# A change to a kernel

A Trainium2 kernel in raw Bass. Each change is traced through the code before it is run; then its result is given, and at the end why.

## The inputs

From the reference program:

~~~python
D_MODEL = 1024
BATCH = 1
SEQ = 512
DEPTH = 1
CHUNK = 64
Q_BLOCK = 128
N_MEM = 256
MIX_WIDTH = D_MODEL
FOX_WIDTH = MIX_WIDTH // 2
HGRN_WIDTH = MIX_WIDTH - FOX_WIDTH
FOX_HEAD_DIM = 64
FOX_HEADS = FOX_WIDTH // FOX_HEAD_DIM
HGRN_KEY_DIM = 128
HGRN_HEADS = HGRN_WIDTH // HGRN_KEY_DIM
HGRN_VAL_DIM = HGRN_WIDTH // HGRN_HEADS
X_HEADS = 4
X_HEAD_DIM = D_MODEL // X_HEADS
D_FF = 4 * D_MODEL
EPS = 1e-6
SPLITS = (FOX_WIDTH, FOX_WIDTH, FOX_WIDTH, FOX_HEADS, HGRN_WIDTH, HGRN_WIDTH, HGRN_WIDTH, HGRN_WIDTH)
IN_COLS = sum(SPLITS)
DEPTH_2 = 2
GRID_W = 64
POOL_WINDOWS = (2, 4, 8, 16)
N_POOL_GROUPS = 4
POOL_GROUP_DIM = D_MODEL // 8
POOL_DIM = N_POOL_GROUPS * POOL_GROUP_DIM
ATT_HEADS = 8
ATT_KV_HEADS = 2
ATT_HEAD_DIM = D_MODEL // 16
ATT_Q_DIM = ATT_HEADS * ATT_HEAD_DIM
ATT_KV_DIM = ATT_KV_HEADS * ATT_HEAD_DIM
ROPE_THETA = 10000.0
EVEN_IN_DIM = POOL_DIM + ATT_Q_DIM + 2 * ATT_KV_DIM
EVEN_MIX_DIM = POOL_DIM + ATT_Q_DIM
MLSTM_HEADS = 8
CONV_K = 5
def setup_inputs(seed=0):
    out = dict(first_inputs(seed))
    for name, value in second_inputs(seed + 1).items():
        if name != "x":
            out[name + "_2"] = value
    return out
def setup_inputs(seed=0):
    import zlib
    import numpy as np
    out = dict(_drawn_inputs(seed))
    spreads = {}
    factors = {'norm_mix_g': 3.332,
     'hgrn_lb_logits': 8.0,
     'hgrn_norm_g': 6.187,
     'norm_x_g': 8.0,
     'norm_mem_g': 8.0,
     'norm_ff_g': 2.985,
     'ev_b_pool_2': 6.106,
     'ev_q_gain_2': 8.0,
     'ev_k_gain_2': 8.0,
     'od_conv_b_2': 25.502}
    for name, (base, spread) in spreads.items():
        noise = np.random.default_rng([zlib.crc32(name.encode()), seed]).standard_normal(out[name].shape)
        drawn = base * np.exp(spread * noise) if base else spread * noise
        out[name] = __import__('jax').numpy.asarray(drawn.astype(out[name].dtype))
    for name, factor in factors.items():
        out[name] = (out[name] * factor).astype(out[name].dtype)
    return out
~~~

## The kernel

This version passes the check below. Parts that the changes do not touch are left out, as marked.

~~~python
from contextlib import ExitStack
import numpy as np
import concourse.bass as bass
from concourse import mybir
F32 = mybir.dt.float32
F32R = mybir.dt.float32r
BF16 = mybir.dt.bfloat16
U32 = mybir.dt.uint32
ALU = mybir.AluOpType
ACT = mybir.ActivationFunctionType
AX = mybir.AxisListType.X
P = 128
D = 1024
S = 512
KC = D // P
TB = S // P
M_MEM = 256
EPS = 1e-6
# ... lines 19 to 35 left out
def plan():
    units = []
    def add(w, k0, kc, c0, cols, blocks=2):
# ... lines 39 to 49 left out
    for c0 in range(0, D, UC):
        add("w_out", 0, KC, c0, UC)
    stage("xkv")
    for c0 in range(0, 2 * D, UC):
        add("w_xkv", 0, KC, c0, UC)
    stage("xq")
    for c0 in range(0, D, UC):
        add("w_xq", 0, KC, c0, UC)
    stage("xo")
    for c0 in range(0, D, UC):
        add("w_xo", 0, KC, c0, UC)
    stage("ff1")
    for g in range(FF1 // D):
        for c0 in range(g * D, (g + 1) * D, UC):
            add("w1", 0, KC, c0, UC)
        for c0 in range(0, D, UC):
# ... lines 66 to 70 left out
    for c0 in range(0, D, UC):
        add("ev_w_out_2", 0, KC, c0, UC)
    for layer in range(2):
        if layer == 1:
            stage("od_in")
            for c0 in range(0, D, UC):
                add("od_w_in_2", 0, KC, c0, UC)
            add("od_w_in_2", 0, KC, 3104 - P, P, 1)
            for c0 in (*range(2 * D, 3 * D, UC), *range(D, 2 * D, UC)):
                add("od_w_in_2", 0, KC, c0, UC)
            stage("od_out")
            for c0 in range(0, D, UC):
                add("od_w_out_2", 0, KC, c0, UC)
        stage(f"ff2_{layer}")
        for g0 in range(0, FF2, D):
            for c0 in range(g0, min(g0 + D, FF2), UC):
                add(f"ffn_w1_2.{layer}", 0, KC, c0, UC)
                add(f"ffn_w3_2.{layer}", 0, KC, c0, UC)
            for c0 in range(0, D, UC):
                add(f"ffn_w2_2.{layer}", g0 // P, min(g0 + D, FF2) // P - g0 // P, c0, UC)
# ... lines 91 to 119 left out
NORMS = {n: i for i, n in enumerate(("mix", "x", "ff1", "ev", "ff2_0", "od", "ff2_1"))}
SQ0 = {n: 8 * (i - 1) + (8 if i > NORMS["ev"] else 0) for n, i in NORMS.items() if i}
# ... lines 122 to 147 left out
def bass_block_pair(nc, a, out):
# ... lines 149 to 161 left out
    hnL = place("hnL", [P, KC, S], F32R)[0]
    uH, UHOFF = place("uH", [P, KC, S], F32R)
    uL, ULOFF = place("uL", [P, KC, S], F32R)
    cst = place("cst", [P, N_CONST, P], F32)[0]
    identb = place("identb", [P, P], BF16)[0]
    causalb = place("causalb", [P, P], BF16)[0]
    cols = place("cols", [P, P], F32)[0]
    adab = place("adab", [P, 96], F32)[0]
    mod = place("mod", [P, 96], F32)[0]
    modp = place("modp", [P, 96], F32)[0]
    small = place("small", [P, 192], F32)[0]
    T, TOFF = [], []
    for i in range(2):
        t, o = place(f"T{i}", [P, S], F32)
        T.append(t)
        TOFF.append(o)
    R, ROFF = [], []
    for i in range(2):
        t, o = place(f"R{i}", [P, S], F32)
        R.append(t)
        ROFF.append(o)
    sq, SQOFF = [], []
    for i in range(2):
        t, o = place(f"sq{i}", [P, S], F32)
        sq.append(t)
        SQOFF.append(o)
    ssum, SSOFF = place("ssum", [P, S], F32)
    gsum, GSOFF = place("gsum", [P, S], F32)
    AR = top[0]
    assert BASE + AR + 57600 <= 229344, AR
    ident = cst[:, C_IDENT, :]
    ones = cst[:, C_ONES, :]
    eps = small[:, 0:1]
    nmax = small[:, 4:8]
    rsum = small[:, 8:12]
    rinv = small[:, 12:16]
    lb = small[:, 16:20]
    omlb = small[:, 20:24]
    lbt = small[:, 24:40]
    condc = small[:, 40:48]
    fbias = small[:, 48:49]
    gbias = small[:, 49:50]
    mstat = small[:, 56:64]
    mden = small[:, 64:72]
    hstat = small[:, 72:104]
    hrs = small[:, 104:136]
    nmraw = small[:, 136:140]
    warm = small[:, 140:141]
    root = small[:, 168:172]
    rootinv = small[:, 150:154]
# ... lines 212 to 217 stand in the diff
    vrow = place("vrow", [P, P], F32, AR + 16384)[0]
    brow = place("brow", [P, P], F32, AR + 16896)[0]
    fv = place("fv", [P, TB, 512], F32, AR + 16384)[0]
    gq = place("gq", [P, HG_H, S], F32, AR + 24576)[0]
    gk = place("gk", [P, HG_H, S], F32, AR + 32768)[0]
    gi = place("gi", [P, TB, 512], F32, AR + 40960)[0]
    gg = place("gg", [P, HG_H, S], F32, AR + 49152)[0]
    pr = [place(f"pr{i}", [P, S], F32, HN + (26624 if i == 3 else 2048 * i))[0] for i in range(PR_RING)]
    pT = [place(f"pT{i}", [P, TB, S], F32, HN + 6144 + 8192 * i)[0] for i in range(2)]
    fpr = R + [ssum, gsum]
    fpT = place("fpT", [P, 20 * P], F32, ULOFF + 6144)[0]
    qe = [place(f"qe{o}", [P, S], F32R, AR + 2048 * o)[0] for o in range(4)]
    qd = [place(f"qd{o}", [P, S], F32R, AR + 8192 + 2048 * o)[0] for o in range(4)]
    ke = [place(f"ke{o}", [P, S], F32R, UHOFF + 2048 * o)[0] for o in range(4)]
    kdd = [place(f"kdd{o}", [P, S], F32R, SQOFF[0] if o == 3 else ULOFF + 2048 * o)[0] for o in range(4)]
    kl = [place(f"kl{o}", [P, S], F32R, SQOFF[1] if o == 3 else AR + 40960 + 2048 * o)[0] for o in range(4)]
    fbc = T
    frows = nc.dram_tensor("frows", [FOX_H, S], F32, kind="Internal").ap()
    fz = place("fz", [FOX_H, S], F32, TOFF[0])[0]
    frow = [place(f"frow{i}", [FOX_H, S], F32, o)[0] for i, o in enumerate((ROFF[1], ROFF[0], TOFF[1]))]
    gb = place("gb", [P, HG_H, S], F32, UHOFF + 8192)[0]
    lnf = gb
    lvl = place("lvl", [P, 8, P], F32, AR + 8192)[0]
    ho = place("ho", [P, HG_H, S], F32, AR + 12288)[0]
    dd = [place(f"dd{i}", [P, 8, S], F32, HN + 16384 * i)[0] for i in range(2)]
    at_ = [place(f"at{i}", [P, TB, P], F32, SQOFF[i])[0] for i in range(2)]
    qb = place("qb", [P, S], F32, ULOFF + 8192)[0]
    kd = place("kd", [P, S], F32, ULOFF + 10240)[0]
    ed = place("ed", [P, S], F32, ULOFF + 12288)[0]
    kdT = place("kdT", [P, 3, P], F32, TOFF[1])[0]
    st = place("st", [P, 3, P], F32, TOFF[0])[0]
    lnH = [place(f"lnH{i}", [P, TB, P], F32R, o)[0] for i, o in enumerate((ROFF[0], SSOFF))]
    lnL = [place(f"lnL{i}", [P, TB, P], F32R, o)[0] for i, o in enumerate((ROFF[1], GSOFF))]
    hraw = place("hraw", [P, 9, P], F32, AR + 8192)[0]
    hsum = place("hsum", [P, 9, P], F32R, AR)[0]
    memH = place("memH", [P, KC, M_MEM], F32R, AR)[0]
    memL = place("memL", [P, KC, M_MEM], F32R, AR + 8192)[0]
    mtok = place("mtok", [P, 2, D], F32, AR + 49152)[0]
    xk = place("xk", [P, KC, M_MEM], F32, AR + 16384)[0]
    xv = place("xv", [P, 2, D], F32, AR + 24576)[0]
    xq = place("xq", [P, KC, S], F32, AR + 32768)[0]
    mdump = place("mdump", [P, D], F32, HN)[0]
    xdump = place("xdump", [P, D], F32, AR + 20480)[0]
    mT = [place(f"mT{i}", [P, M_MEM], F32, ROFF[i])[0] for i in range(2)]
    adaw = [place(f"adaw{i}", [P, KC, UC], F32, AR + 8192 * i)[0] for i in range(ADA_RING)]
    adacc = [place(f"adacc{i}", [P, UC], F32, AR + 8192 * ADA_RING + 1024 * i)[0] for i in range(2)]
    pu = place("pu", [P, 4, S + 24], F32, AR)[0]
    evq = place("evq", [P, 5, S], F32, AR + 8704)[0]
    evv = place("evv", [P, TB, P], F32, AR + 18944)[0]
    evf = R[0]
# ... lines 268 to 279 left out
    hs = place("hs", [P, TB, D], F32, AR)[0]
    vx = place("vx", [P, TB, ML_H, ML_V + 1], F32, AR + 16512)[0]
    mo = place("mo", [P, TB, D], F32, AR + 33024)[0]
    hgain = place("hgain", [P, D], F32, AR + 49408)[0]
# ... lines 284 to 289 left out
            offset = [AR + 57088, ULOFF + 15360, AR + 55552, AR + 53504]
        wt.append([place(f"wt{i}{j}", [P, (TB - j if i % 2 == 0 else j + 1) * P], F32, offset[j])[0] for j in range(TB)])
    cy = place("cy", [P, KC, S], F32, UHOFF)[0]
    hsq = T
    grow = place("grow", [P, S], F32, TOFF[0])[0]
    irow = place("irow", [64, S], F32, TOFF[1])[0]
    lrow = place("lrow", [64, S], F32, ROFF[0])[0]
    Frow = place("Frow", [64, S], F32, ROFF[1])[0]
    Mrow = place("Mrow", [64, S], F32, SQOFF[0])[0]
    erow = place("erow", [64, S], F32, SQOFF[1])[0]
    bcr = R + sq
    mrows = nc.dram_tensor("mrows", [64, S], F32, kind="Internal").ap()
    ccol = place("ccol", [P, TB, 64], F32, SSOFF)[0]
    ecol = place("ecol", [P, TB, 64], F32, GSOFF)[0]
    otok = place("otok", [P, TB, D], F32, AR)[0]
    def early(x, L):
        return x.rearrange("p (n t) -> p n t", t=2 * L)[:, :, 0:L]
    def late(x, L):
        return x.rearrange("p (n t) -> p n t", t=2 * L)[:, :, L:2 * L]
    with ExitStack() as ctx:
        ps = [ctx.enter_context(nc.psum_tensor(f"ps{i}", [P, S], F32)) for i in range(8)]
        def sem(name):
            return ctx.enter_context(nc.semaphore(name))
        raw_in = [sem(f"raw_in{i}") for i in range(2)]
        w_hi, w_lo = sem("w_hi"), sem("w_lo")
        blk_done = sem("blk_done")
        blk_taken = sem("blk_taken")
        op_t, op_hi, op_lo = sem("op_t"), sem("op_hi"), sem("op_lo")
        sq_done, sq_added, sum_done, root_done, inv_done, bc_done = (
            sem("sq_done"), sem("sq_added"), sem("sum_done"), sem("root_done"), sem("inv_done"), sem("bc_done"))
        cst_in, x_in, vec_in, vec_tr, vec_cols = sem("cst_in"), [sem(f"x_in{i}") for i in range(TB)], sem("vec_in"), sem("vec_tr"), sem("vec_cols")
        x_tr, x_cols = sem("x_tr"), sem("x_cols")
        setup, setup_d = sem("setup"), sem("setup_d")
        dstep = sem("dstep")
        astep = sem("astep")
        gstep = sem("gstep")
        sc_done, mx_done, ex_done, pn_done, tp_done, pt_done, pv_done = (
            sem("sc_done"), sem("mx_done"), sem("ex_done"), sem("pn_done"), sem("tp_done"), sem("pt_done"), sem("pv_done"))
        f_hi = sem("f_hi")
        f_l, f_rows, f_out, f_bc = sem("f_l"), sem("f_rows"), sem("f_out"), [sem(f"f_bc{i}") for i in range(2)]
        lvl_in = sem("lvl_in")
        h_act, h_fk, h_ln = sem("h_act"), sem("h_fk"), sem("h_ln")
        h_in, h_cast, h_lt, h_lh, h_ll, h_x = sem("h_in"), sem("h_cast"), sem("h_lt"), sem("h_lh"), sem("h_ll"), sem("h_x")
        h_e, h_q, h_k, h_pl, h_at = sem("h_e"), sem("h_q"), sem("h_k"), sem("h_pl"), sem("h_at")
        h_qb, h_kd, h_kt, h_kts, h_sp, h_st, h_o, h_os = (
            sem("h_qb"), sem("h_kd"), sem("h_kt"), sem("h_kts"), sem("h_sp"), sem("h_st"), sem("h_o"), sem("h_os"))
        h_sq, h_sum, h_rs, h_inv, h_bc = sem("h_sq"), sem("h_sum"), sem("h_rs"), sem("h_inv"), sem("h_bc")
        mem_in, m_root, m_n, m_tr, m_t = sem("mem_in"), sem("m_root"), sem("m_n"), sem("m_tr"), sem("m_t")
        ada_in = [sem(f"ada_in{i}") for i in range(ADA_RING)]
        ada_step = sem("ada_step")
# ... lines 340 to 345 stand in the diff
        g_qh, g_ql, g_kl = sem("g_qh"), sem("g_ql"), sem("g_kl")
        p_done, p_mm = sem("p_done"), sem("p_mm")
        gain_in, c_pad, c_y, c_silu, o_sig = sem("gain_in"), sem("c_pad"), sem("c_y"), sem("c_silu"), sem("o_sig")
        r_g, r_sel, r_i, r_abs, r_ln, r_rows, r_em, r_tr, r_cols = (
            sem("r_g"), sem("r_sel"), sem("r_i"), sem("r_abs"), sem("r_ln"), sem("r_rows"), sem("r_em"), sem("r_tr"), sem("r_cols"))
        mrow_out, bc_in = sem("mrow_out"), [sem(f"bc_in{i}") for i in range(BC_RING)]
        l_qk, l_w, l_a, l_wm, l_o, l_h = sem("l_qk"), sem("l_w"), sem("l_a"), sem("l_wm"), sem("l_o"), sem("l_h")
        n_sq, n_sum, n_rs, n_inv, n_h, n_tr, n_g = (
            sem("n_sq"), sem("n_sum"), sem("n_rs"), sem("n_inv"), sem("n_h"), sem("n_tr"), sem("n_g"))
        o_tr, o_cp, o_out = sem("o_tr"), sem("o_cp"), sem("o_out")
        block = ctx.enter_context(nc.Block())
        def weight_view(name):
            if "." in name:
                name, layer = name.split(".")
                w = a[name][int(layer)]
            else:
                w = a[name][0]
            return w.rearrange("(k p) n -> p k n", p=P)
        @block.sync
        def _(sp):
            def load(n, value=None, src=None):
                w, k0, kc, c0, c, _ = UNITS[n]
                if n >= 2:
                    sp.wait_ge(w_lo, halves((n if value is None else value) - 1))
                if src is None:
                    src = weight_view(w)[:, k0:k0 + kc, c0:c0 + c]
                sp.dma_start(raw[n % 2][:, 0:kc, 0:c], src).then_inc(raw_in[n % 2], 16)
            def loads(first, last):
                for n in range(first, last):
                    load(n)
            sp.dma_start(cst[:], a["const"].rearrange("c p m -> p c m")).then_inc(cst_in, 16)
            rows = [("norm_mix_g", V_MIX, 8), ("norm_x_g", V_X, 8), ("norm_mem_g", V_MEM, 8), ("norm_ff_g", V_FF, 8),
                    ("final_norm_g", V_FINAL, 8), ("hgrn_lb_logits", V_LB, 8), ("hgrn_norm_g", V_HG, 1), ("c_2", V_C, 8),
                    ("ev_b_pool_2", V_BPOOL, 4), ("ev_pool_scale_2", V_SPOOL, 4), ("od_conv_w_2", V_CW, 40),
                    ("od_conv_b_2", V_CB, 8)]
            for tb in range(TB):
                sp.dma_start(xtok[:, tb, :], a["x"][0, tb * P:(tb + 1) * P, :]).then_inc(x_in[tb], 16)
            for name, r0, count in rows:
                src = a[name]
                nd = len(src.shape)
                flat = {1: "a -> a", 2: "a b -> (a b)", 3: "a b c -> (a b c)"}[nd]
                src = src if nd == 1 else src.rearrange(flat)
                sp.dma_start(vrow[r0:r0 + count, :], src.rearrange("(r m) -> r m", m=P)).then_inc(vec_in, 16)
            for name, r0 in (("ev_q_gain_2", V_QG), ("ev_k_gain_2", V_KG)):
                for half in range(2):
                    sp.dma_start(vrow[r0:r0 + 1, half * 64:half * 64 + 64], a[name][0:1, :]).then_inc(vec_in, 16)
            sp.dma_start(brow[0:96, :], a["ada_b_2"].rearrange("l (r m) -> (l r) m", m=P)).then_inc(vec_in, 16)
            sp.dma_start(fbias[0:8, :], a["fox_f_bias"].rearrange("a b -> b a")).then_inc(vec_in, 16)
            sp.dma_start(gbias[96:128, :], a["od_gate_b_2"].rearrange("a b -> b a")).then_inc(vec_in, 16)
            def gates_everywhere(h):
# ... lines 396 to 426 left out
            with sp.Fori(0, 3) as i:
                for u in range(8):
                    if u < 4:
                        load(n0 + u, i * 8 + (n0 + u), w1v[:, :, bass.ds(i * D + u * UC, UC)])
# ... lines 431 to 441 left out
            def gated_ffn(layer):
                n0 = AT[f"ff2_{layer}"][0]
                w1v, w3v, w2v = (weight_view(f"ffn_w{j}_2.{layer}") for j in (1, 3, 2))
                with sp.Fori(0, 2) as i:
                    for u in range(12):
                        if u < 8:
                            src = (w1v, w3v)[u % 2][:, :, bass.ds(i * D + (u // 2) * UC, UC)]
# ... lines 449 to 458 left out
            sp.dma_start(hgain[:], a["od_head_gain_2"].rearrange("o h v -> o (h v)").to_broadcast([P, D])).then_inc(gain_in, 16)
# ... lines 460 to 480 left out
        def _(pool):
# ... lines 482 to 490 left out
            def second_low(name, n, value=None):
                pool.wait_ge(inv_done, NORMS[name] + 1)
# ... lines 493 to 516 left out
            pool.wait_ge(e_inv, 1)
# ... lines 518 to 582 left out
        def _(act):
            acts = [0]
            def chain(ins):
                acts[0] += 1
                ins.then_inc(astep, 1)
                act.wait_ge(astep, acts[0])
# ... lines 589 to 596 left out
            def squares(name, b, js, gain=None):
                for j in js:
                    act.wait_ge(blk_taken, TAKEN[b + j + 1])
                    for g in range(1 if gain is None else 2):
# ... lines 601 to 604 left out
                        elif NORMS[name] >= 2:
                            act.wait_ge(sum_done, NORMS[name] - 1)
                        scale = gain(j) if g else 1.0
                        nc.scalar.activation(sq[q % 2][:], xT[:, j, :], ACT.Square, scale=scale).then_inc(sq_done, 1)
            def highs_and_squares(n, name, b, first=0, gain=None):
# ... lines 610 to 614 left out
                nc.scalar.activation(warm, eps, ACT.Sqrt)
            def roots(name):
                act.wait_ge(sum_done, NORMS[name])
                act.wait_ge(inv_done, NORMS[name])
                nc.scalar.activation(root, ps[6][:, 0:4], ACT.Sqrt, bias=eps, scale=1.0 / D).then_inc(root_done, 1)
# ... lines 620 to 733 left out
            for tb in range(TB):
                act.wait_ge(x_in[tb], 16)
                chain(nc.scalar.activation(xdump[:], xtok[:, tb, :], ACT.Square, accum_out=msq[:, tb:tb + 1]))
            nc.scalar.activation(root, msq, ACT.Sqrt, bias=eps, scale=1.0 / D).then_inc(root_done, 1)
# ... lines 738 to 784 left out
            nc.scalar.activation(warm, eps, ACT.Sqrt)
            act.wait_ge(h_sum, HG_H)
            nc.scalar.activation(hstat[:, 0:16], ps[4][:, 0:16], ACT.Sqrt, bias=eps, scale=1.0 / P).then_inc(h_rs, 1)
# ... lines 788 to 791 left out
            act.wait_ge(mem_in, 32)
            for mb in range(2):
                chain(nc.scalar.activation(mdump[:], mtok[:, mb, :], ACT.Square, accum_out=mstat[:, mb:mb + 1]))
            nc.scalar.activation(mstat[:, 4:6], mstat[:, 0:2], ACT.Sqrt, bias=eps, scale=1.0 / D).then_inc(m_root, 1)
            high(n + 2)
            for half in range(2):
                high(n + 3 + half)
                for j in range(4 * half, 4 * half + 4):
                    high_op(Q0["mem"] + j, memH[:, j, :], mT[j % 2][:], (m_t, j + 1))
                squares("x", BLOCK0[n], range(2 * half, 2 * half + 2))
            m = AT["xkv"][0]
            squares("x", BLOCK0[n], range(4, 6))
            high(m + 1)
            squares("x", BLOCK0[n], range(6, KC))
            nc.scalar.activation(warm, eps, ACT.Sqrt)
            n = AT["xkv"][0]
            high(n + 2)
            roots("x")
            for u in range(2, 8):
                high(n + u + 1)
                if u >= 4:
                    norm_high(Q0["x_norm"], 2 * (u - 4))
                    norm_high(Q0["x_norm"], 2 * (u - 4) + 1)
            for n in range(*ranges("xq")):
                high(n + 1)
            attention("cross")
            n = AT["xo"][0]
            highs_and_squares(n, "ff1", BLOCK0[n])
            roots("ff1")
            norm_highs(Q0["ff1_norm"], unit=AT["ff1"][0] + 1)
            n0, b0, q0 = AT["ff1"][0], AT["ff1"][1], Q0["ff1_u"]
            t0 = TAKEN[b0]
            def squared_relu(i, last=False):
                for u in range(8):
                    if u < 4:
                        for c in range(2):
                            act.wait_ge(blk_done, i * 16 + (b0 + 2 * u + c + 1))
                            act.wait_ge(blk_taken, i * 16 + (t0 + 2 * u + c - 1))
                            nc.scalar.activation(R[c][:], ps[(b0 + 2 * u + c) % 4][:], ACT.Relu).then_inc(relu_done, 1)
                    if not last:
                        high(n0 + u + 2, i, 8, 16)
                    elif u < 4:
                        high(n0 + u + 2, i, 8, 16)
                    if u < 4:
                        for c in range(2):
                            act.wait_ge(blk_taken, i * 16 + (t0 + 2 * u + c + 1))
                            nc.scalar.activation(uH[:, 2 * u + c, :], T[(q0 + c) % 2][:], ACT.Copy).then_inc(op_hi, 1)
            with act.Fori(0, 3) as i:
                squared_relu(i)
            squared_relu(3, True)
# ... lines 842 to 848 stand in the diff
            def head_norm_square(p):
                j = HEAD_ORDER[p]
                act.wait_ge(blk_taken, b + (p + 2 if p else 1))
                nc.scalar.activation(gs[:, j, :], evq[:, j, :], ACT.Square).then_inc(g_sq, 1)
            def head_norm_roots(ps_):
                for p in ps_:
                    act.wait_ge(g_sum, p + 1)
                    chain(nc.scalar.activation(gs[:, HEAD_ORDER[p], :], ps[SUM_BANK[p]][:], ACT.Ln, bias=eps, scale=1.0 / 64))
                for p in ps_:
                    nc.scalar.activation(gs[:, HEAD_ORDER[p], :], gs[:, HEAD_ORDER[p], :], ACT.Exp, scale=-0.5).then_inc(g_rs, 1)
            nc.scalar.preload_act_table_set("natural_log_exp_and_others")
            high(n + 2)
            head_norm_square(0)
            head_norm_roots((0,))
            head_norm_square(1)
            high(n + 3)
            head_norm_square(2)
            head_norm_roots((1, 2))
            head_norm_square(3)
            high(n + 4)
            head_norm_square(4)
            head_norm_roots((3, 4))
            high(n + 5)
            def queries_high(o):
                act.wait_ge(g_roped, o + 2)
                nc.scalar.activation(gqe[o][0:64, :], evq[0:64, o, :], ACT.Copy)
                nc.scalar.activation(gqd[o][64:128, :], evq[64:128, o, :], ACT.Copy).then_inc(g_qh, 1)
            queries_high(0)
            for j in range(2):
                act.wait_ge(g_dup, j + 1)
                nc.scalar.activation(kdH[:, j, :], ps[DUP_BANK[j]][:], ACT.Copy).then_inc(g_kd, 1)
            queries_high(1)
            attention("grid", {2: lambda: queries_high(2), 6: lambda: queries_high(3)})
            for j in range(4):
                tq[0] += 1
                high_op(Q0["ev_mix"] + 4 + j, uH[:, j, :], T[j % 2][:], (op_t, tq[0]))
            def gated_ffn(layer):
                name = f"ff2_{layer}"
                n0, b0 = AT[name]
                q0 = Q0[name + "_u"]
                t0, s0 = TAKEN[b0], SILUS[b0]
                def pair(p, i=None):
                    last = 0 if i is not None else 1
                    n, b = n0 + 24 * last + 2 * p, b0 + 48 * last + 4 * p
                    taken = None if i is None else i * 16
                    for c in range(2):
                        act.wait_ge(blk_done, add(None if i is None else i * 24, b + c + 1))
                        act.wait_ge(blk_taken, add(taken, TAKEN[b] - 1 + c))
                        nc.scalar.activation(R[c][:], ps[(b + c) % 4][:], ACT.Silu).then_inc(silu_done, 1)
                    high(n + 2, i, 12, 24)
# ... lines 899 to 960 left out
            def head_roots(h):
                act.wait_ge(n_sum, h + 1)
                root = hrs[:, h * TB:(h + 1) * TB]
                chain(nc.scalar.activation(root, hstat[:, h * TB:(h + 1) * TB], ACT.Ln, bias=eps, scale=1.0 / ML_V))
                nc.scalar.activation(root, root, ACT.Exp, scale=-0.5).then_inc(n_rs, 1)
# ... lines 966 to 1001 left out
        def _(dve):
            steps = [0]
            def chain(ins):
                steps[0] += 1
                ins.then_inc(dstep, 1)
                dve.wait_ge(dstep, steps[0])
            def norm_add(name, j, twice=False):
                for g in range(2 if twice else 1):
                    q = SQ0[name] + (2 * j + g if twice else j)
                    acc = (ssum, gsum)[g]
                    if j == 0 and g == 0:
                        dve.wait_ge(sum_done, NORMS[name] - 1)
# ... lines 1014 to 1027 left out
            def newton(r, mean, t):
                chain(nc.vector.tensor_tensor(t, r, r, ALU.mult))
                chain(nc.vector.scalar_tensor_tensor(out=t, in0=mean, scalar=-0.5, in1=t, op0=ALU.mult, op1=ALU.mult))
                return nc.vector.scalar_tensor_tensor(out=r, in0=t, scalar=1.5, in1=r, op0=ALU.add, op1=ALU.mult)
            def inverse_root(name):
                if NORMS[name]:
                    dve.wait_ge(root_done, NORMS[name] + 1)
                    dve.wait_ge(bc_done, NORMS[name])
                else:
                    dve.wait_ge(astep, TB)
                mean = (ps[6][:, 0:4] if NORMS[name] else msq, 1.0 / D)
                chain(nc.vector.tensor_scalar(nt1, *mean, EPS, ALU.mult, ALU.add))
                dve.wait_ge(root_done, NORMS[name] + 1)
                chain(nc.vector.reciprocal(rootinv, root))
                newton(rootinv, nt1, nt2).then_inc(inv_done, 1)
# ... lines 1043 to 1049 left out
            def normed_steps(name, gain, q0, shift=None, bank=4):
                dve.wait_ge(bc_done, NORMS[name] + 1)
# ... lines 1052 to 1065 left out
            def normed(name, gain, q0, shift=None, bank=4):
                inverse_root(name)
# ... lines 1068 to 1084 left out
            def attention(kind, beside={}):
# ... lines 1086 to 1089 left out
                for s in range(ns + 8 + late):
# ... lines 1091 to 1097 left out
                    if 1 <= s <= ns:
                        m = (g - 1) % PR_RING
                        dve.wait_ge(ex_done, g)
                        chain(nc.vector.reciprocal(rinv[:, m:m + 1], rsum[:, m:m + 1]))
# ... lines 1102 to 1106 left out
            def fox_attention(beside):
                ns = FOX_H * TB
                for s in range(ns + 8):
# ... lines 1110 to 1118 left out
                    if 1 <= s <= ns:
                        m, w = (s - 1) % PR_RING, ((s - 1) % TB + 1) * P
                        dve.wait_ge(ex_done, s)
                        chain(nc.vector.reciprocal(rinv[:, m:m + 1], rsum[:, m:m + 1]))
# ... lines 1123 to 1126 left out
            nc.vector.memset(eps, EPS).then_inc(setup_d, 1)
# ... lines 1128 to 1148 left out
            chain(nc.vector.reciprocal(lbt[:, 4:8], lbt[:, 0:4]))
            chain(nc.vector.tensor_tensor(lb, lbt[:, 8:12], lbt[:, 4:8], ALU.mult))
            chain(nc.vector.tensor_scalar(omlb, lb, -1.0, 1.0, ALU.mult, ALU.add))
            chain(nc.vector.tensor_scalar(small[:, 148:149], cols[:, V_QG:V_QG + 1], GA_SCALE, None, ALU.mult))
# ... lines 1153 to 1267 left out
            chain(nc.vector.tensor_scalar(hstat[:, 16:32], ps[4][:, 0:16], 1.0 / P, EPS, ALU.mult, ALU.add))
            chain(nc.vector.reciprocal(hrs[:, 0:16], hstat[:, 0:16]))
            newton(hrs[:, 0:16], hstat[:, 16:32], hrs[:, 16:32]).then_inc(h_inv, 1)
# ... lines 1271 to 1284 left out
            for j in range(KC):
                residual(b + j, j)
                if j == 1:
                    dve.wait_ge(m_root, 1)
                    chain(nc.vector.reciprocal(mstat[:, 2:4], mstat[:, 4:6]))
# ... lines 1290 to 1303 left out
            for u in range(8):
# ... lines 1305 to 1310 left out
                if u == 1:
                    inverse_root("x")
# ... lines 1313 to 1324 left out
            def conditioning(layer, i, m):
                group = ADA_GROUP[layer]
                acc = adacc[m % 2][:]
                dve.wait_ge(ada_in[m % ADA_RING], i * (16 * group // ADA_RING) + 16 * (24 * layer // ADA_RING + m // ADA_RING + 1))
                dve.wait_ge(ada_mm, i * group + (24 * layer + m + 1))
                for k in range(KC):
                    if k == 0:
                        ins = nc.vector.tensor_scalar(acc, adaw[m % ADA_RING][:, 0, :], condc[:, 0:1], None, ALU.mult)
                    else:
                        dve.wait_ge(ada_step, i * (7 * group) + (7 * (24 * layer + m) + k))
                        ins = nc.vector.scalar_tensor_tensor(out=acc, in0=adaw[m % ADA_RING][:, k, :], scalar=condc[:, k:k + 1],
                                                             in1=acc, op0=ALU.mult, op1=ALU.add)
                    ins.then_inc(ada_acc if k == KC - 1 else ada_step, 1)
            def modulations(layer, i):
                n = 2 * ADA_GROUP[layer]
                dve.wait_ge(ada_mm, i * (n // 2) + (24 * layer + n // 2 + 2))
                at = bass.ds(i * n + 48 * layer, n)
                nc.vector.tensor_tensor(mod[:, at], ps[5][:, 0:n], adab[:, at], ALU.add).then_inc(mod_done, 1)
            def plus_one(layer):
                done = (4, 7)[layer]
                dve.wait_ge(mod_done, done)
                half = slice(48 * layer, 48 * layer + 48)
                nc.vector.tensor_scalar(modp[:, half], mod[:, half], 1.0, None, ALU.add).then_inc(mod_done, 1)
                dve.wait_ge(mod_done, done + 1)
            def hidden(u, i):
                for c in range(2):
                    b, q = b0 + 2 * u + c, q0 + 2 * u + c
                    dve.wait_ge(relu_done, i * 8 + (2 * u + c + 1))
                    dve.wait_ge(op_lo, i * 8 + (q - 1))
                    nc.vector.scalar_tensor_tensor(out=T[q % 2][:], in0=ps[b % 4][:], scalar=0.0, in1=R[c][:],
                                                   op0=ALU.max, op1=ALU.mult).then_inc(blk_taken, 1)
                for c in range(2):
                    q = q0 + 2 * u + c
                    dve.wait_ge(op_hi, i * 8 + (q + 1))
                    nc.vector.tensor_tensor(uL[:, 2 * u + c, :], T[q % 2][:], uH[:, 2 * u + c, :].bitcast(F32),
                                            ALU.subtract).then_inc(op_lo, 1)
            with dve.Fori(0, 3) as i:
                for u in range(8):
                    conditioning(0, i, u)
                    if u < 4:
                        hidden(u, i)
                    else:
                        for c in range(2):
                            b = b0 + 2 * u + c
                            residual(b, 2 * (u - 4) + c, None, i * 16 + b)
                modulations(0, i)
            plus_one(0)
            chain(nc.vector.tensor_tensor(gm, modp[:, 8:16], cols[:, V_FINAL:V_FINAL + 8], ALU.mult))
            for u in range(4):
                hidden(u, 3)
# ... lines 1375 to 1391 stand in the diff
                steps[0] += 1
            dve.wait_ge(dstep, steps[0])
            chain(nc.vector.memset(pu[:, :, 0:8], 0.0))
            chain(nc.vector.memset(pu[:, :, 8 + S:S + 24], 0.0))
            n, b = AT["ev_in"]
            def take_head(b, p):
                take(b, evq[:, HEAD_ORDER[p], :], ps[b % 4][:])
            def head_gain(p):
                j = HEAD_ORDER[p]
                dve.wait_ge(g_rs, p + 1)
                gain = small[:, 148:149] if j < 4 else cols[:, V_KG:V_KG + 1]
                nc.vector.scalar_tensor_tensor(out=evq[:, j, :], in0=evq[:, j, :], scalar=gain, in1=gs[:, j, :],
                                               op0=ALU.mult, op1=ALU.mult).then_inc(g_n, 1)
            def rotate(p):
                j = HEAD_ORDER[p]
                dve.wait_ge(g_rot, p + 1)
                chain(nc.vector.tensor_tensor(T[p % 2][:], ps[ROPE_BANK[p]][:], sinb[:], ALU.mult))
                chain(nc.vector.tensor_tensor(evq[:, j, :], evq[:, j, :], cosb[:], ALU.mult))
                nc.vector.tensor_tensor(evq[:, j, :], evq[:, j, :], T[p % 2][:], ALU.add).then_inc(g_roped, 1)
            def take_pool(j):
                take(b + 6 + j, pu[:, j, 8:8 + S], ps[(b + 6 + j) % 4][:])
            take_head(b, 0)
            take(b + 1, evf[:], ps[(b + 1) % 4][:])
            take_head(b + 2, 1)
            head_gain(0)
            take_head(b + 3, 2)
            take_head(b + 4, 3)
            head_gain(1)
            head_gain(2)
            dve.wait_ge(ev_in, 64)
            rotate(0)
            take_head(b + 5, 4)
            dve.wait_ge(v_tr, 1)
            nc.vector.tensor_copy(evv[:], ps[4][:].rearrange("p (a c) -> p a c", a=TB)).then_inc(v_row, 1)
            take_pool(0)
            head_gain(3)
            head_gain(4)
            take_pool(1)
            rotate(1)
            rotate(2)
            def queries_low(o):
                dve.wait_ge(g_qh, o + 1)
                nc.vector.tensor_tensor(gqe[o][64:128, :], evq[0:64, o, :], gqe[o][0:64, :].bitcast(F32), ALU.subtract)
                nc.vector.tensor_tensor(gqd[o][0:64, :], evq[64:128, o, :], gqd[o][64:128, :].bitcast(F32),
                                        ALU.subtract).then_inc(g_ql, 1)
            def keys_low(j):
                dve.wait_ge(g_kd, j + 1)
                nc.vector.tensor_tensor(kdL[:, j, :], ps[DUP_BANK[j]][:], kdH[:, j, :].bitcast(F32), ALU.subtract).then_inc(g_kl, 1)
            queries_low(0)
            take_pool(2)
# ... lines 1442 to 1565 left out
            def heads_out(h, d):
# ... lines 1567 to 1573 left out
                chain(nc.vector.reciprocal(mden[:, 4:8], mden[:, 0:4]))
# ... lines 1575 to 1588 left out
            def normed_head(h):
                mean, r, t = hnt[:, 4 * h:4 * h + 4], hrs[:, 4 * h:4 * h + 4], hnt[:, 32 + 4 * h:36 + 4 * h]
                chain(nc.vector.tensor_scalar(mean, hstat[:, 4 * h:4 * h + 4], 1.0 / ML_V, EPS, ALU.mult, ALU.add))
                dve.wait_ge(n_rs, h + 1)
                newton(r, mean, t).then_inc(n_inv, 1)
# ... lines 1594 to 1639 left out
        def _(pe):
# ... lines 1641 to 1712 left out
            def norm_sum(name, twice=False):
# ... lines 1714 to 1725 left out
                ins.then_inc(sum_done, 1)
            def broadcast(src, bank):
                for tb in range(TB):
                    ins = nc.tensor.transpose(ps[bank][:, tb * P:(tb + 1) * P], src[:, tb:tb + 1].to_broadcast([P, P]), ident)
                return ins
            def norm_broadcast(name):
                pe.wait_ge(inv_done, NORMS[name] + 1)
                broadcast(rootinv, 4).then_inc(bc_done, 1)
# ... lines 1734 to 1993 left out
            for h in range(HG_H):
                broadcast(hrs[:, 4 * h:4 * h + 4], (5, 6, 7, 4)[h]).then_inc(h_bc, 1)
# ... lines 1996 to 2003 left out
                    break
                pe.wait_ge(m_n, 2)
                for j in range(4 * u - 4, 4 * u):
                    if j >= 4:
                        pe.wait_ge(op_lo, Q0["mem"] + j - 3)
                    for mb in range(2):
                        ins = nc.tensor.transpose(ps[4 + j % 4][:, mb * P:(mb + 1) * P], mtok[:, mb, j * P:(j + 1) * P], ident)
                    ins.then_inc(m_tr, 1)
            n = AT["xkv"][0]
            for u in range(8):
                if u < 4:
                    feature_unit(n + u, memH, memL, M_MEM, need=chunks_of(Q0["mem"]) if u == 0 else None)
                else:
                    token_unit(n + u, memH, memL, ((0,), (1,)))
                if u == 1:
                    norm_sum("x")
                if u == 2:
                    norm_broadcast("x")
            for u, n in enumerate(range(*ranges("xq"))):
                feature_unit(n, hnH, hnL, need=chunks_of(Q0["x_norm"]) if u == 0 else None)
            attention("cross")
            for u, n in enumerate(range(*ranges("xo"))):
                feature_unit(n, uH, uL, need=all_chunks_of(Q0["x_att"]) if u == 0 else None, whole=True)
            norm("ff1")
            n0, b0 = AT["ff1"]
            def conditioning_sums(layer, i, m):
                group = ADA_GROUP[layer]
                pe.wait_ge(ada_acc, i * group + (24 * layer + m + 1 + ADA_RING))
                if m == 0:
                    pe.wait_ge(mod_done, i + (1, 5)[layer])
                nc.tensor.matmul(ps[5][:, 2 * m:2 * m + 1], adacc[m % 2][:, 0:P], ones[:, 0:1], start=True, stop=True)
                nc.tensor.matmul(ps[5][:, 2 * m + 1:2 * m + 2], adacc[m % 2][:, P:UC], ones[:, 0:1],
                                 start=True, stop=True).then_inc(ada_mm, 1)
            def sums_inside(layer, i, u, chunkwise):
                if u == 0:
                    return {}
                if chunkwise:
                    return {"beside": lambda k: conditioning_sums(layer, i, u - 1) if k == KC // 2 else None}
                return {"between": lambda: conditioning_sums(layer, i, u - 1)}
            def squared_relu(i, last=False):
                for u in range(8):
                    inside = {} if last else sums_inside(0, i, u, u == 4)
                    if u < 4:
                        feature_unit(n0 + u, hnH, hnL, need=chunks_of(Q0["ff1_norm"]) if u == 0 else None, i=i, du=8, dt=16, **inside)
                    else:
                        feature_unit(n0 + u, uH, uL, need=(lambda k: i * 8 + (Q0["ff1_u"] + k + 1)) if u == 4 else None,
                                     i=i, du=8, dt=16, **inside)
                if not last:
                    conditioning_sums(0, i, 7)
            with pe.Fori(0, 3) as i:
                squared_relu(i)
# ... lines 2055 to 2062 stand in the diff
                    pe.wait_ge(g_sq, p + 1)
                    if p == 3:
                        pe.wait_ge(v_row, 1)
                    if p == 4:
                        pe.wait_ge(g_rs, 2)
                    nc.tensor.matmul(ps[SUM_BANK[p]][:], cst[:, C_HALF, :], gs[:, HEAD_ORDER[p], :], start=True, stop=True).then_inc(g_sum, 1)
            def rotations(ps_):
                for p in ps_:
                    pe.wait_ge(g_n, p + 1)
                    if p == 2:
                        pe.wait_ge(g_roped, 1)
                    nc.tensor.matmul(ps[ROPE_BANK[p]][:], cst[:, C_ROT, :], evq[:, HEAD_ORDER[p], :], start=True,
                                     stop=True).then_inc(g_rot, 1)
            def keys_twice():
                rotations((3, 4))
                for j in range(2):
                    pe.wait_ge(g_roped, 2 + j)
                    nc.tensor.matmul(ps[DUP_BANK[j]][:], cst[:, C_DUP0 + j, :], evq[:, 4, :], start=True, stop=True).then_inc(g_dup, 1)
            feature_unit(n, hnH, hnL, need=chunks_of(Q0["ev_norm"]))
            feature_unit(n + 1, hnH, hnL, between=lambda: head_norm_sums((0,)))
            feature_unit(n + 2, hnH, hnL, between=lambda: head_norm_sums((1, 2)))
            rotations((0,))
            pe.wait_ge(blk_taken, TAKEN[BLOCK0[n] + 2])
            for tb in range(TB):
                ins = nc.tensor.transpose(ps[4][:, tb * P:(tb + 1) * P], evf[:, tb * P:(tb + 1) * P], ident)
            ins.then_inc(v_tr, 1)
            feature_unit(n + 3, hnH, hnL, between=lambda: head_norm_sums((3, 4)))
            rotations((1, 2))
            feature_unit(n + 4, hnH, hnL, between=keys_twice)
            attention("grid")
            for j in range(4):
                pe.wait_ge(p_done, j + 1)
                if j >= 2:
                    pe.wait_ge(op_lo, Q0["ev_mix"] + 4 + j - 1)
                nc.tensor.matmul(ps[2 + j % 2][:], wpool[:, j, :], pd[:, j, :], start=True, stop=True).then_inc(p_mm, 1)
            for u, n in enumerate(range(*ranges("ev_out"))):
                feature_unit(n, uH, uL, need=all_chunks_of(Q0["ev_mix"]) if u == 0 else None, whole=True)
            def gated_ffn(layer):
                name = f"ff2_{layer}"
                n0, b0 = AT[name]
                q0 = Q0[name + "_u"]
                with pe.Fori(0, 2) as i:
                    for u in range(12):
                        inside = sums_inside(1, i, u, u == 8) if layer == 0 else {}
                        if u < 8:
                            feature_unit(n0 + u, hnH, hnL, need=chunks_of(Q0[name + "_norm"]) if u == 0 else None,
                                         i=i, du=12, dt=16, ds=8, **inside)
                        else:
                            feature_unit(n0 + u, uH, uL, need=(lambda k: i * 8 + (q0 + k + 1)) if u == 8 else None,
                                         i=i, du=12, dt=16, ds=8, **inside)
# ... lines 2113 to 2270 left out
def kernel(**inputs):
# ... lines 2272 to 2282 left out
    out = nc.dram_tensor("out_0_dram", (1, S, D), _mybir.dt.float32, kind="ExternalOutput").ap()
# ... lines 2284 to 2286 left out
~~~

## The check

Each version is built for the chip and then run in the instruction-level simulator with its race detector on. The run must end, and the outputs must be finite and agree with the reference within bounds. A version can fail by a data race, a semaphore race, a deadlock, NaN or inf, wrong values, a read of memory that it has not written, or a refusal by the build. The simulator fills memory that was never written with NaN and refuses most reads of bytes that still belong to an earlier tile.

## Change 1, to the kernel above

~~~diff
--- before.py
+++ after.py
@@ -212,6 +212,8 @@
     msq = small[:, 154:158]
     nt1 = small[:, 172:176]
     nt2 = small[:, 176:180]
+    root2 = small[:, 180:184]
+    nt3 = small[:, 184:188]
     hnt = adab[:, 0:64]
     gm = small[:, 160:168]
     xtok = place("xtok", [P, TB, D], F32, AR)[0]
@@ -340,6 +342,7 @@
         ada_acc, ada_mm, mod_done = sem("ada_acc"), sem("ada_mm"), sem("mod_done")
         relu_done, silu_done = sem("relu_done"), sem("silu_done")
         e_ms, e_root, e_inv = sem("e_ms"), sem("e_root"), sem("e_inv")
+        e_bc = sem("e_bc")
         v_tr, v_row = sem("v_tr"), sem("v_row")
         ev_in, g_sq, g_sum, g_rs, g_n, g_rot, g_roped, g_dup, g_kd = (
             sem("ev_c_in"), sem("g_sq"), sem("g_sum"), sem("g_rs"), sem("g_n"), sem("g_rot"), sem("g_roped"), sem("g_dup"), sem("g_kd"))
@@ -842,7 +845,7 @@
             highs_and_squares(n0 + 28, "ev", b0 + 56, 1, lambda j: cols[:, V_FINAL + j:V_FINAL + j + 1])
             roots("ev")
             act.wait_ge(e_ms, 1)
-            nc.scalar.activation(root, nt1, ACT.Sqrt).then_inc(e_root, 1)
+            nc.scalar.activation(root2, nt3, ACT.Sqrt).then_inc(e_root, 1)
             norm_highs(Q0["ev_norm"], lambda j: mod[:, j:j + 1], AT["ev_in"][0] + 1)
             n = AT["ev_in"][0]
             b = TAKEN[BLOCK0[n]]
@@ -1375,17 +1378,21 @@
             residual_and_sums(b0 + 56, "ev", None, True)
             def mcol(t, layer, part):
                 return lambda j: t[:, layer * 48 + part * 8 + j:layer * 48 + part * 8 + j + 1]
-            inverse_root("ev")
+            dve.wait_ge(root_done, NORMS["ev"] + 1)
+            dve.wait_ge(bc_done, NORMS["ev"])
+            chain(nc.vector.tensor_scalar(nt1, ps[6][:, 0:4], 1.0 / D, EPS, ALU.mult, ALU.add))
+            chain(nc.vector.tensor_scalar(nt2, ps[6][:, 4:8], 1.0 / D, None, ALU.mult))
+            nc.vector.scalar_tensor_tensor(out=nt3, in0=nt1, scalar=EPS, in1=nt2, op0=ALU.mult, op1=ALU.add).then_inc(e_ms, 1)
+            chain(nc.vector.reciprocal(rootinv, root))
+            dve.wait_ge(e_ms, 1)
+            newton(rootinv, nt1, nt2).then_inc(inv_done, 1)
             dve.wait_ge(inv_done, NORMS["ev"] + 1)
-            chain(nc.vector.tensor_tensor(msq, rootinv, rootinv, ALU.mult))
-            chain(nc.vector.scalar_tensor_tensor(out=nt1, in0=ps[6][:, 4:8], scalar=1.0 / D, in1=msq, op0=ALU.mult, op1=ALU.mult))
-            nc.vector.tensor_scalar(nt1, nt1, EPS, None, ALU.add).then_inc(e_ms, 1)
             dve.wait_ge(e_root, 1)
-            chain(nc.vector.reciprocal(msq, root))
-            chain(newton(msq, nt1, nt2))
-            nc.vector.tensor_tensor(msq, msq, rootinv, ALU.mult).then_inc(e_inv, 1)
+            chain(nc.vector.reciprocal(msq, root2))
+            newton(msq, nt3, nt2).then_inc(e_inv, 1)
             for _ in normed_steps("ev", lambda j: gm[:, j:j + 1], Q0["ev_norm"], mcol(mod, 0, 0), 5):
                 pass
+            dve.wait_ge(e_bc, 1)
             for j in range(KC):
                 nc.vector.scalar_tensor_tensor(out=xT[:, j, :], in0=xT[:, j, :], scalar=cols[:, V_FINAL + j:V_FINAL + j + 1],
                                                in1=ps[4][:], op0=ALU.mult, op1=ALU.mult).then_inc(dstep, 1)
@@ -2055,8 +2062,9 @@
             squared_relu(3, True)
             norm_sum("ev", True)
             pe.wait_ge(e_inv, 1)
-            broadcast(rootinv, 4)
             broadcast(msq, 5).then_inc(bc_done, 1)
+            pe.wait_ge(inv_done, NORMS["ev"] + 1)
+            broadcast(rootinv, 4).then_inc(e_bc, 1)
             n = AT["ev_in"][0]
             def head_norm_sums(ps_):
                 for p in ps_:
~~~

### Trace

1. The diff in order.
 - Names: `root2 = small[:, 180:184]` and `nt3 = small[:, 184:188]`.
 - Semaphores: a new `e_bc`.
 - ScalarE: the second root reads `nt3` and writes `root2`, instead of `nt1` and `root`.
 - VectorE: `inverse_root("ev")` is expanded inline. It adds `nt2` from `ps[6][:, 4:8]` and `nt3` from `nt1` and `nt2`. `e_ms` moves before the first reciprocal, the product with `rootinv` goes, and `e_inv` sits on the second Newton. `dve.wait_ge(e_bc, 1)` is added before the `xT` loop.
 - TensorE: `msq` is broadcast first, into bank 5, with `bc_done`; then comes a wait on `inv_done`, and `rootinv` is broadcast into bank 4 with `e_bc`.

2. New columns. `small` is `[P, 192]`, so 180:188 lies inside it. The printed neighbours are `root` 168:172, `nt1` 172:176 and `nt2` 176:180, and no printed view of `small` reaches past 180. `nt3` is first written by VectorE before `e_ms`; `root2` is first written by ScalarE before `e_root`. Both writes come ahead of the reads under those names. No existing tile moves.

3. Algebra. Let m1 be the mean of the squares and m2 the mean of the gained squares.
 - Before: `rootinv` = (m1+eps)^-1/2, then `msq` = rootinv · (m2·rootinv² + eps)^-1/2. This equals (m2 + eps·(m1+eps))^-1/2.
 - After: `nt1` = m1+eps, `nt2` = m2, and `nt3` = `nt1`·EPS + `nt2` = eps·(m1+eps) + m2.
 - `msq` = nt3^-1/2 without any later product, so the dropped multiplication is accounted for. Newton is r·(1.5 − 0.5·mean·r²), and it gets `mean=nt3`, the same number whose root was taken. The values agree up to rounding.

4. PSUM inputs on VectorE. `nt1` reads `ps[6][:, 0:4]` and `nt2` reads `ps[6][:, 4:8]`, one PSUM input per instruction, which the Trainium skill's PSUM page allows. The third instruction reads two SBUF tensors that start at the same partition. Were columns 4:8 written in time? `norm_sum("ev", True)` ends in `ins.then_inc(sum_done, 1)`, and matmuls complete in program order. `roots` waits for `sum_done` at `NORMS["ev"]` = 3, and VectorE waits for `root_done` at 4. Its body is partly left out, but the removed code read the same columns behind the same chain of semaphores.

5. Bank 6 collision. ScalarE reads bank 6 in `roots("ev")` and increments `root_done` on that activation. VectorE waits for `root_done` at `NORMS["ev"] + 1` before either read. The later ScalarE root reads `nt3` in SBUF only, so the engines never overlap on the bank. A later TensorE write to bank 6 follows `e_inv` in TensorE order, and `e_inv` follows both VectorE reads.

6. Does a same-engine read on VectorE run ahead of its write?
 - `chain` on `nt1` and `chain` on `nt2` each wait for `dstep`, so the combination reads settled values.
 - The combination is not chained but carries `e_ms`. Next is `chain(reciprocal(rootinv, root))`, which touches neither `nt1`, `nt2` nor `nt3`.
 - `dve.wait_ge(e_ms, 1)` then precedes Newton, whose first act is to overwrite `nt2` as scratch. The write-after-read on `nt2` is thus closed.
 - Inside Newton the first two steps are chained. The last carries `inv_done`, and `dve.wait_ge(inv_done, NORMS["ev"] + 1)` follows.
 - Second Newton: `reciprocal(msq, root2)` is chained after `e_root`; its scratch `nt2` was last read in a chained or awaited step. Its last instruction writes `msq` and signals `e_inv`.

7. Hand-over to ScalarE. `act.wait_ge(e_ms, 1)` precedes the read of `nt3`, and `e_root` rides on the activation that writes `root2`. VectorE waits for it. Can ScalarE rewrite `root` while VectorE still takes its reciprocal? The second root no longer touches `root`; the next writer is `roots("ff2_0")`, which waits for `inv_done` at 4, after that reciprocal. The overlap introduced here is free of shared bytes.

8. Deadlock question. VectorE sends `e_ms` without needing ScalarE beyond `root_done`. ScalarE sends `root_done`, then waits for `e_ms`, then sends `e_root`. VectorE finishes its first Newton and receives `e_root`, then sends `e_inv`. TensorE waits for `e_inv`, sends `bc_done`, finds `inv_done` already at 4, and sends `e_bc`. VectorE waits for `bc_done` inside `normed_steps`, then for `e_bc`. Between the two TensorE signals there is only the already met wait. No cycle forms.

9. Broadcast order. `normed_steps(..., 5)` waits for `bc_done` at 4 and uses bank 5, which now holds `msq` whole when `bc_done` rises: the increment is on the last of four transposes. Meanwhile TensorE may write bank 4 while VectorE reads bank 5; different banks do not collide. The `xT` loop reads `ps[4]` only after `e_bc`, which sits on the last transpose into bank 4. Without that wait this read would race; the line is present.

10. Reuse of `rootinv`. Formerly `bc_done` covered both broadcasts. The next write to `rootinv` is in the norm `ff2_0`, whose code waits for `bc_done` at 4, and that no longer proves the bank 4 broadcast read it. VectorE has already passed `dve.wait_ge(e_bc, 1)` by then, so the read is over. Bank 4's next TensorE writer in print is the transposes of `evf`, behind `blk_taken` from a VectorE take issued after the `xT` loop and its `dstep` wait; `SUM_BANK`'s values are left out.

11. Counters. `dstep` totals fall from ten to eight chained increments in this stretch, but `steps[0]` counts at build time, and the `xT` loop's `steps[0] += 1` stays. `inv_done`, `bc_done`, `root_done`, `e_ms`, `e_root` and `e_inv` still rise once each here. `e_bc` has one increment and one waiter. `pool.wait_ge(e_inv, 1)` keeps its meaning; what Pool does next is left out, yet the signal still follows the `rootinv` write.

12. Weighing. The riskiest new access is VectorE's read of `ps[4]` after the split broadcasts, closed by `dve.wait_ge(e_bc, 1)`; next is the overwriting of `nt2`, closed by `dve.wait_ge(e_ms, 1)`. The formula is the same quantity, and the new operands are legal. The remaining doubt is a left-out use of columns 180:188. The forecast is that the version passes.

Verdict before the run: it passes the check (chance of passing: 91 in 100).

### Result

The version passed the check.

## Why change 1 passed

A near version failed with a data race:

~~~text
PsumBankConflict: PSUM bank conflict (core 0): DVE READ(ps6) and the earlier Activation READ(ps6) both use PSUM bank 6, partitions 0-31, and nothing orders them: the earlier instruction is Activation instruction #405 and engine DVE is only synchronized with Activation instructions through #403.
Prior Instruction I-2558 : ACT Activation wait:S[inv_done]>=3 out=[dt.float32@small_67_set+168:[[192, 128], [1, 4]]] in=[dt.float32@ps6_set:[[512, 128], [1, 4]], dt.float32@small_67_set:[[192, 128], [1, 1]], 0.0009765625, 0] func=ActivationFunctionType.Sqrt  update:S[root_done]++1
[cut]
~~~

From that version to this one:

~~~diff
--- before.py
+++ after.py
@@ -1379,10 +1379,9 @@
             def mcol(t, layer, part):
                 return lambda j: t[:, layer * 48 + part * 8 + j:layer * 48 + part * 8 + j + 1]
-            dve.wait_ge(sum_done, NORMS["ev"])
+            dve.wait_ge(root_done, NORMS["ev"] + 1)
             dve.wait_ge(bc_done, NORMS["ev"])
             chain(nc.vector.tensor_scalar(nt1, ps[6][:, 0:4], 1.0 / D, EPS, ALU.mult, ALU.add))
             chain(nc.vector.tensor_scalar(nt2, ps[6][:, 4:8], 1.0 / D, None, ALU.mult))
             nc.vector.scalar_tensor_tensor(out=nt3, in0=nt1, scalar=EPS, in1=nt2, op0=ALU.mult, op1=ALU.add).then_inc(e_ms, 1)
-            dve.wait_ge(root_done, NORMS["ev"] + 1)
             chain(nc.vector.reciprocal(rootinv, root))
             dve.wait_ge(e_ms, 1)
~~~

The place most likely to break is bank 6. ScalarE takes its root from `ps[6][:, 0:4]`, while VectorE reads columns 0:4 for `nt1` and 4:8 for `nt2`. What keeps them apart is `dve.wait_ge(root_done, NORMS["ev"] + 1)`, a wait for 4, placed ahead of both reads. The increment rides on the ScalarE activation itself.

The near version had `dve.wait_ge(sum_done, NORMS["ev"])` there, which orders VectorE after TensorE's sums and says nothing about ScalarE's root. Its `root_done` wait stood only before the reciprocal of `root`. The message names the activation on `ps6` that updates `root_done`, as instruction #405, with VectorE synchronized only through #403. The part of it printed here does not identify the VectorE instruction beyond a read of `ps6`; likely it is the `nt1` or `nt2` line.

The deciding rule comes from the message and the Trainium skill's PSUM page alike: two engines on one bank and quadrant collide, two reads included. In the kernel before the change, `inverse_root` held the same `root_done` wait before its read.

The second risk, VectorE reading `ps[4]` after the split broadcasts, is held by `dve.wait_ge(e_bc, 1)`. Removing that wait was not run.

The trace in hindsight. Step 5 decided it: it put the `root_done` wait before both bank 6 reads, and the near version's message shows what happens when that wait comes later. Step 12 ranked the `ps[4]` read as riskiest; the near run instead bears on bank 6.

Recounted: `root_done` and `bc_done` reach 4, `sum_done` 3, and the chained increments are ten before and eight after.

Steps 2, 4, 10 and 11 touched left-out lines: other uses of `small`, the body of `norm_sum`, the values of `SUM_BANK`, and Pool after `e_inv`. The pass settles these doubts for the simulator; nothing here was run on a chip.

To carry over. When a helper is expanded inline and its waits are reordered, check for each PSUM read that the wait before it covers the other reading engine as well as the writer, since two engines reading one bank and quadrant collide.
